# A change to a kernel

A Trainium2 kernel in raw Bass. Each change is traced through the code before it is run; then its result is given, and at the end why.

## The inputs

From the reference program:

~~~python
D_MODEL = 1024
BATCH = 1
SEQ = 1024
DEPTH = 2
N_MIXERS = 4
N_MEM = 256
EPS = 1e-6
ROPE_THETA = 10000.0
POS_OFFSET_MAX = 4096
CHUNK = 64
D_MIX = 768
XA_HEADS = 4
XA_HEAD_DIM = 64
D_XA = XA_HEADS * XA_HEAD_DIM
GLA_HEADS = 4
GLA_DK = D_MIX // 2 // GLA_HEADS
GLA_DV = D_MIX // GLA_HEADS
GLA_RANK = 16
GLA_GATE_NORM = 16.0
DIL_GROUPS = ((128, 1), (512, 4), (2048, 16))
DIL_HEADS = 4
DIL_HEAD_DIM = 128
DIL_BLOCK = 128
D_DIL = DIL_HEADS * DIL_HEAD_DIM
SSM_HEAD_DIM = 64
SSM_HEADS = D_MIX // SSM_HEAD_DIM
SSM_GROUPS = 2
SSM_STATE = 128
SSM_CONV = 4
HGRN_EXPAND = 128
HGRN_HEADS = D_MIX // HGRN_EXPAND
HGRN_DK = HGRN_EXPAND
HGRN_DV = D_MIX // HGRN_HEADS
D_FF = 2816
FFN_CONV = 3
kernel_name = "hybrid_interleaved_gla_dilated_ssd_hgrn2_block"
F32 = jnp.float32
~~~

The reference program's inputs, by name, type and shape:

~~~text
x: float32 [1, 1024, 1024]
mem: float32 [1, 256, 1024]
positions: int32 [1, 1024]
mem_norm: float32 [1024]
mix_norm: float32 [2, 1024]
xa_w_kv: float32 [2, 1024, 512]
xa_q_norm: float32 [2, 64]
xa_k_norm: float32 [2, 64]
ffn_norm: float32 [2, 1024]
ffn_w_up: float32 [2, 1024, 5632]
ffn_conv_w: float32 [2, 3, 5632]
ffn_conv_b: float32 [2, 5632]
ffn_w_down: float32 [2, 2816, 1024]
a_w_in: float32 [1024, 2576]
a_w_gate2: float32 [16, 384]
a_b_gate: float32 [384]
a_o_norm: float32 [192]
a_w_out: float32 [1024, 1024]
b_w_in: float32 [1024, 4864]
b_q_norm: float32 [128]
b_k_norm: float32 [128]
b_w_out: float32 [768, 1024]
c_w_in: float32 [1024, 2316]
c_conv_w: float32 [4, 1280]
c_conv_b: float32 [1280]
c_dt_bias: float32 [12]
c_a_log: float32 [12]
c_d: float32 [12]
c_norm: float32 [768]
c_w_out: float32 [1024, 1024]
d_w_in: float32 [1024, 3328]
d_lower_bounds: float32 [2, 768]
d_o_norm: float32 [128]
d_w_out: float32 [1024, 1024]
~~~

## The kernel

This version passes the check below. Parts that the changes do not touch are left out, as marked.

~~~python
import concourse.bass as bass
from concourse import mybir
from concourse.alu_op_type import AluOpType as ALU
import math
from contextlib import ExitStack
F32 = mybir.dt.float32
F32R = mybir.dt.float32r
ACT = mybir.ActivationFunctionType
AX = mybir.AxisListType
P = 128
D = 1024
SEQ = 1024
# ... lines 13 to 40 left out
def ffn_phase(nc, ph, psum, ident, neg_half, X, hT_hi, hT_lo, w_up, conv_w, conv_b, w_down, x_out, raws, next_gain=None, next_w=None):
    with ExitStack() as ctx:
        ctx.callback(nc.all_engine_barrier)
        def sb(name, shape, dt=F32):
            return ctx.enter_context(nc.sbuf_tensor(f"{ph}_{name}", shape, dt))
        def sem(name):
            return phase_semaphore(nc, ctx, f"{ph}_{name}")
# ... lines 48 to 88 left out
        def over_groups(eng, group):
# ... lines 90 to 94 left out
            group(GROUPS - 1, (GROUPS - 1) % 2, last=True)
# ... lines 96 to 99 left out
        def _(sp):
            def group(g, par, last=False):
# ... lines 102 to 125 left out
        def _(act):
            def high_up(n_slot, n):
                act.wait_ge(up_loaded[n_slot], n * 8 + (loaded_before[n_slot] - 8 * n_slot))
                nc.scalar.activation(up_hi[n_slot][:, :, :], up_raw[n_slot], ACT.Copy).then_inc(up_high, 1)
            def high_down(g):
# ... lines 131 to 133 left out
                nc.scalar.activation(down_hi[:, :, :], down_raw[:, :, :], ACT.Copy).then_inc(down_high, 1)
            def high_last_down():
                act.wait_ge(down_loaded, GROUPS * 16)
                for c in range(2):
                    nc.scalar.activation(last_down[0][c], down_raw[:, c, :], ACT.Copy).then_inc(down_high, 1)
# ... lines 139 to 141 left out
            def group(g, par, last=False):
                if not is_first(g):
                    high_down(g - 1)
                for c in range(2):
                    for j in range(2):
                        n = g * 4 + 2 * c + j
                        act.wait_ge(up_done, n + 1)
                        if not (last and c):
# ... lines 150 to 156 left out
                        if j == 1:
# ... lines 158 to 162 left out
                            nc.scalar.activation(act_hi[par][:, c, :], conv_out[0][:, :], ACT.Copy).then_inc(act_high, 1)
# ... lines 164 to 175 left out
        def _(dve):
# ... lines 177 to 198 left out
            def group(g, par, last=False):
                if not is_first(g):
                    low_down(g - 1)
                for c in range(2):
                    for j in range(2):
                        n = g * 4 + 2 * c + j
                        if not (last and c):
# ... lines 206 to 228 left out
                if not is_first(g):
                    add_group(g - 1, range(8, 12))
                    if last:
# ... lines 232 to 249 left out
        def _(pe):
# ... lines 251 to 256 left out
            def down_group(g, par, norm=None):
                pe.wait_ge(act_split, g * 2 + 2)
                pe.wait_ge(down_split, g + 1 if not (isinstance(g, int) and g == GROUPS - 1) else GROUPS + 1)
                for i in range(2 * TT):
# ... lines 261 to 263 left out
                    for c in range(2):
# ... lines 265 to 269 left out
                        last = split_matmul(nc, psum[:, 4 + i % 4, :], act_hi[par][:, c, tok], act_lo[par][:, c, tok],
                                            hi, lo, c == 0, c == 1)
                    last.then_inc(down_done, 1)
                    if norm and half and t >= LAG:
                        norm.pe(pe, t - LAG)
            def group(g, par, last=False):
# ... lines 276 to 308 left out
CHUNK = 64
# ... lines 310 to 313 left out
class Norm:
    def __init__(self, nc, ctx, ph, psum, pairs, ident, neg_half, plan, scaled_rows=None, gained_cols=None):
        self.nc, self.psum, self.pairs, self.ident, self.neg_half, self.plan = nc, psum, pairs, ident, neg_half, plan
        def sb(name, shape):
            return ctx.enter_context(nc.sbuf_tensor(f"{ph}_{name}", shape, F32))
        def sem(name):
            return phase_semaphore(nc, ctx, f"{ph}_{name}")
# ... lines 321 to 328 left out
        self.turned = sem("turned")
# ... lines 330 to 332 left out
    def act_square(self, act, t, rows):
        if t >= 2:
            act.wait_ge(self.turned, t - 1)
        self.nc.scalar.activation(self.scaled_rows[t % 2][:, :], rows, ACT.Square,
                                  accum_out=self.sums[:, t:t + 1]).then_inc(self.squared, 1)
    def act_scale(self, act, t, rows):
        act.wait_ge(self.rstd_ready, t + 1)
        self.nc.scalar.activation(self.scaled_rows[t % 2][:, :], rows, ACT.Copy, scale=self.rstd[:, t:t + 1]).then_inc(self.scaled, 1)
# ... lines 341 to 351 left out
    def pe(self, pe, t):
# ... lines 353 to 357 left out
        turn.then_inc(self.turned, 1)
    def dve_gain(self, dve, t):
        n = len(self.gained_cols)
        dve.wait_ge(self.turned, t + 1)
# ... lines 362 to 365 left out
    def act_high(self, act, t):
        act.wait_ge(self.gained, t + 1)
        self.nc.scalar.activation(self.plan[t][0], self.cols(t), ACT.Copy).then_inc(self.high, 1)
# ... lines 369 to 374 left out
class OutWeights:
    def __init__(self, nc, ctx, ph, chunks, w_out, raws, ahead):
        def sb(name):
            return ctx.enter_context(nc.sbuf_tensor(f"{ph}_{name}", [P, chunks, D], F32R, side="right"))
        self.nc, self.chunks, self.w, self.raws, self.ahead = nc, chunks, w_out, raws, ahead
        self.hi, self.lo = sb("w_hi"), sb("w_lo")
        self.high, self.split = (phase_semaphore(nc, ctx, f"{ph}_w_{n}") for n in ("high", "split"))
        self.before = list(raws.count)
# ... lines 383 to 390 left out
    def high_part(self, act, k):
        self.wait_loaded(act, k)
        self.nc.scalar.activation(self.hi[:, k, :], self.raws.tiles[k % 2][:, :], ACT.Copy).then_inc(self.high, 1)
# ... lines 394 to 407 left out
def out_phase(nc, ph, psum, ident, neg_half, XY, weights, x_dram, gain, out_hi, out_lo, w_up, stage=None):
    chunks, raws, w_split = weights.chunks, weights.raws, weights.split
    with ExitStack() as ctx:
        ctx.callback(nc.all_engine_barrier)
        def sb(name, shape, dt=F32):
            return ctx.enter_context(nc.sbuf_tensor(f"{ph}_{name}", shape, dt))
        def sem(name):
            return phase_semaphore(nc, ctx, f"{ph}_{name}")
# ... lines 416 to 451 left out
        def _(act):
            act.dma_start(gain_t[:, :], gain.rearrange("(d p) -> p d", p=P), allow_slow_non_contiguous=True).then_inc(gain_loaded, 16)
            def y_part(t):
# ... lines 455 to 457 left out
                nc.scalar.activation(y_hi[:, :, :], y_cols(t), ACT.Copy).then_inc(y_high, 1)
# ... lines 459 to 506 left out
        def _(pe):
# ... lines 508 to 517 left out
            for t in range(TT):
# ... lines 519 to 521 left out
                for half in range(2):
                    cols = slice(half * HALF, (half + 1) * HALF)
                    for k in range(chunks):
                        if t == 0 and half == 0:
                            pe.wait_ge(w_split, k + 1)
                        last = split_matmul(nc, psum[:, 2 * (t % 2) + half, :], y_hi[:, k, :], y_lo[:, k, :],
                                            w_hi[:, k, cols], w_lo[:, k, cols], k == 0, k == chunks - 1)
                    last.then_inc(summed, 1)
# ... lines 530 to 537 left out
class WeightSlots:
    def __init__(self, nc, ctx, name, width, early=None):
        def sb(n, dt=F32):
            return [ctx.enter_context(nc.sbuf_tensor(f"{name}_{n}{i}", [P, DC // 2, width], dt, side="right")) for i in range(2)]
# ... lines 542 to 545 left out
        self.split = phase_semaphore(nc, ctx, f"{name}_split")
# ... lines 547 to 549 left out
    def load(self, sp, s, w):
        S, kh = self.base + s, s % 2
        if S < 2 and self.early:
            return
        if S >= 2:
            sp.wait_ge(self.split, S - 1)
        sp.dma_start(self.raw[kh][:, :, 0:w.shape[1]], half_rows(w, kh)).then_inc(self.loaded[kh], 16)
    def wait_loaded(self, eng, s):
        S = self.base + s
        if S < 2 and self.early:
            eng.wait_ge(self.early.loaded[S], self.early.count[S])
        else:
            eng.wait_ge(self.loaded[s % 2], 16 * (S // 2 + (0 if self.early else 1)))
# ... lines 563 to 567 left out
    def high_part(self, act, s, w):
        raw, hi, lo = self.parts(s, w)
        self.wait_loaded(act, s)
        self.nc.scalar.activation(hi, raw, ACT.Copy).then_inc(self.high, 1)
# ... lines 572 to 590 left out
def project_phase(nc, ph, psum, ident, neg_half, blocks, slots, extra_loads=(), guest=None, saves=None,
# ... lines 592 to 607 left out
    with ExitStack() as ctx:
        ctx.callback(nc.all_engine_barrier)
        def sb(name, shape, dt=F32):
            return ctx.enter_context(nc.sbuf_tensor(f"{ph}_{name}", shape, dt))
        def sem(name):
            return phase_semaphore(nc, ctx, f"{ph}_{name}")
# ... lines 614 to 629 left out
        turned, turn_out = sem("turned"), sem("turn_out")
# ... lines 631 to 637 left out
        def _(sp):
# ... lines 639 to 647 left out
            if saves:
                upto = first_tile[saves[0] + 1]
                sp.wait_ge(free["act"], max(v for who, v in freed[:upto] if who == "act"))
                sp.wait_ge(turn_out, heads_before[upto])
# ... lines 652 to 661 left out
        def over_tiles(split, tile, turn, visit):
# ... lines 663 to 665 left out
            for b in range(len(blocks)):
                for group, last in groups_of(b):
                    for bt in before:
                        turn(*bt)
                    if last and b + 1 < len(blocks):
# ... lines 671 to 673 left out
                    if last and b + 1 < len(blocks):
# ... lines 675 to 680 left out
        def _(act):
# ... lines 682 to 684 left out
            def tile(b, t):
                blk, T = blocks[b], first_tile[b] + t
                n = blk["w"].shape[1]
                acc = psum[:, bank_of(b, t), 0:n]
                act.wait_ge(done, T + 1)
                if blk["kind"] == "heads":
                    H, dim = heads_before[T], blk["dim"]
# ... lines 692 to 696 left out
                else:
                    nc.scalar.activation(blk["dest"](t), acc, ACT.Silu if blk["kind"] == "gate" else ACT.Copy).then_inc(free["act"], 1)
            def turn(b, t):
                blk, T = blocks[b], first_tile[b] + t
                if blk["kind"] != "heads":
                    return
                H, n = heads_before[T], blk["w"].shape[1]
                act.wait_ge(turned, H + 1)
                for i, (dst, src) in enumerate(blk["dest"](t, psum[:, 6 + H % 2, 0:n])):
                    ins = nc.scalar.activation(dst, src, ACT.Copy)
                ins.then_inc(turn_out, 1)
# ... lines 708 to 723 left out
        def _(dve):
# ... lines 725 to 727 left out
            def tile(b, t):
                blk, T = blocks[b], first_tile[b] + t
                n = blk["w"].shape[1]
                acc = psum[:, bank_of(b, t), 0:n]
                if blk["kind"] == "gate":
                    dve.wait_ge(free["act"], freed[T][1])
# ... lines 734 to 738 left out
                H, dim = heads_before[T], blk["dim"]
                nh, buf = n // dim, rows if blk.get("rope") else roped[H % 3]
                dve.wait_ge(rstd_ready, H + 1)
                if H >= 3:
                    dve.wait_ge(turned, H - 2)
# ... lines 744 to 752 left out
                dve.wait_ge(link, links[0])
                half = dim // 2
                if extra_loads and links[0] == 1:
                    dve.wait_ge(extra_loaded, 16 * len(extra_loads))
                cos, sin = (x[:, t, :].unsqueeze(1).broadcast_to([P, nh, half]) for x in blk["rope"])
                x = buf[:, 0:n].rearrange("p (h two k) -> p h two k", two=2, k=half)
                o = roped[H % 3][:, 0:n].rearrange("p (h two k) -> p h two k", two=2, k=half)
                c = cross[:, 0:n].rearrange("p (h two k) -> p h two k", two=2, k=half)
                for two in range(2):
                    nc.vector.tensor_tensor(o[:, :, two, :], x[:, :, two, :], cos, ALU.mult)
                    ins = nc.vector.tensor_tensor(c[:, :, two, :], x[:, :, 1 - two, :], sin, ALU.mult)
                links[0] += 1
                ins.then_inc(link, 1)
                dve.wait_ge(link, links[0])
                nc.vector.tensor_tensor(o[:, :, 0, :], o[:, :, 0, :], c[:, :, 0, :], ALU.subtract)
                nc.vector.tensor_tensor(o[:, :, 1, :], o[:, :, 1, :], c[:, :, 1, :], ALU.add).then_inc(rows_ready, 1)
            over_tiles(split, tile, lambda b, t: None, lambda k: guest and guest.dve(dve, k))
        @block.tensor
        def _(pe):
            before = []
            def turns():
                for b, t in before:
                    blk, T = blocks[b], first_tile[b] + t
                    if blk["kind"] != "heads":
                        continue
                    H, n = heads_before[T], blk["w"].shape[1]
                    pe.wait_ge(rows_ready, H + 1)
                    if H >= 2:
                        pe.wait_ge(turn_out, H - 1)
                    for i in range(n // P):
                        ins = nc.tensor.transpose(psum[:, 6 + H % 2, i * P:(i + 1) * P],
                                                  roped[H % 3][:, i * P:(i + 1) * P], ident[:, :])
                    ins.then_inc(turned, 1)
            for b, blk in enumerate(blocks):
                n = blk["w"].shape[1]
                for g, (group, last_group) in enumerate(groups_of(b)):
                    G = first_group[b] + g
                    if G >= 2:
                        b2, tiles2 = all_groups[G - 2]
                        for who in ("act", "dve"):
                            upto = [v for w, v in freed[:first_tile[b2] + tiles2[-1] + 1] if w == who]
                            if upto:
                                pe.wait_ge(free[who], upto[-1])
                    for kh in range(2):
                        pe.wait_ge(slots.split, base + 2 * b + kh + 1)
                        for t in group:
                            for d in range(half_d):
                                dd = kh * half_d + d
                                last = split_matmul(nc, psum[:, bank_of(b, t), 0:n],
                                                    blk["pick"](blk["stat"][0], dd, t), blk["pick"](blk["stat"][1], dd, t),
                                                    w_hi[kh][:, d, 0:n], w_lo[kh][:, d, 0:n], dd == 0, dd == DC - 1)
                            if kh == 1:
                                last.then_inc(done, 1)
                        if kh == 0 and last_group:
                            last.then_inc(first_read, 1)
                        if kh == 0:
                            turns()
                    before[:] = [(b, t) for t in group]
            turns()
        slots.base += 2 * len(blocks)
        slots.ahead = 0
def attention_phase(nc, ph, psum, ident, units, stage=None, loads=(), load_unit=0, ahead=None, room=()):
    U = len(units)
    staged = TT * DIL_HEADS if stage is not None else 0
    with ExitStack() as ctx:
        ctx.callback(nc.all_engine_barrier)
        def sb(name, shape, dt=F32):
            return ctx.enter_context(nc.sbuf_tensor(f"{ph}_{name}", shape, dt))
        def sem(name):
            return phase_semaphore(nc, ctx, f"{ph}_{name}")
        S, T, O = 3, 2, 2
        spare = [x[:, i * 2 * P:(i + 1) * 2 * P] for x in room for i in range(D // (2 * P))]
        buffers = [spare[i] if i < len(spare) else sb(f"buffer{i}", [P, 2 * P])[:, :] for i in range(9)]
        masked, probs, probs_t = buffers[0:3], buffers[3:6], buffers[6:9]
        top = sb("top", [P, U])
        neg_top = sb("neg_top", [P, U])
        total = sb("total", [P, U])
        inv = sb("inv", [P, U])
        scored = sem("scored")
        topped = sem("topped")
# ... lines 833 to 839 stand in the diff
        logged, lse_done = sem("logged"), sem("lse_done")
        loaded = sem("loaded")
        block = ctx.enter_context(nc.Block())
        T_LAG, O_LAG = 2, 3
        @block.tensor
        def _(pe):
            for i in range(U + O_LAG):
                if i < U:
                    q, k, n = units[i][0:3]
                    if loads and i == load_unit:
                        pe.wait_ge(loaded, 16 * len(loads))
                    if i >= S:
                        pe.wait_ge(topped, i - S + 1)
                    nc.tensor.matmul(psum[:, i % S, 0:n], q, k, start=True, stop=True).then_inc(scored, 1)
                u = i - T_LAG
                if 0 <= u < U:
# ... lines 856 to 869 stand in the diff
                        ins = nc.tensor.matmul(psum[:, S + T + u % O, 0:v.shape[-1]], probs_t[u % 3][:, c * P:(c + 1) * P], v,
                                               start=c == 0, stop=c == len(vals) - 1)
                    ins.then_inc(mixed, 1)
        @block.vector
        def _(dve):
            for i in range(U + O_LAG):
                if i < U:
                    n, mask, scale = units[i][2], units[i][3], units[i][6]
                    dve.wait_ge(scored, i + 1)
                    if i >= 3:
                        dve.wait_ge(expd, i - 2)
                    nc.vector.tensor_tensor_reduce(masked[i % 3][:, 0:n], psum[:, i % S, 0:n], mask, 1.0, -3e38,
                                                   ALU.add, ALU.max, top[:, i:i + 1]).then_inc(topped, 1)
                    dve.wait_ge(topped, i + 1)
                    nc.vector.tensor_scalar(neg_top[:, i:i + 1], top[:, i:i + 1], -scale, None, ALU.mult).then_inc(negated, 1)
# ... lines 885 to 894 stand in the diff
                    nc.vector.scalar_tensor_tensor(stage.lse[:, :], top[:, 0:staged], units[0][6], total[:, 0:staged],
                                                   ALU.mult, ALU.add).then_inc(lse_done, 1)
        @block.scalar
        def _(act):
            for i in range(U + O_LAG):
                if i < U:
                    n, scale = units[i][2], units[i][6]
                    act.wait_ge(negated, i + 1)
                    if i >= 3:
# ... lines 904 to 909 stand in the diff
                    act.wait_ge(mixed, u + 1)
                    act.wait_ge(inverted, u + 1)
                    if u < staged and u % 4 == 0 and stage.before(u // 4):
                        act.wait_ge(stage.stored[u // 4 % 2], stage.before(u // 4))
                    nc.scalar.activation(out, psum[:, S + T + u % O, 0:w], ACT.Copy, scale=inv[:, u:u + 1]).then_inc(out_done, 1)
                if i == staged + T_LAG - 1 and staged:
                    act.wait_ge(inverted, staged)
                    nc.scalar.activation(total[:, 0:staged], total[:, 0:staged], ACT.Ln).then_inc(logged, 1)
        @block.sync
        def _(sp):
            for out, src in loads:
                sp.dma_start(out, src).then_inc(loaded, 16)
            if ahead is not None:
                for k in range(2 if staged else DC):
                    ahead.load_ahead(sp, k)
            if staged:
                for t in range(TT):
                    sp.wait_ge(out_done, 4 * t + 4)
                    stage.store(sp, t)
                    if ahead is not None and t % 2 == 1:
                        ahead.load_ahead(sp, 2 + t // 2)
                sp.wait_ge(lse_done, 1)
                stage.store_lse(sp)
        if ahead is not None:
            @block.gpsimd
            def _(pool):
                ahead.split_ahead(pool)
        if staged:
            stage.groups += 1
def gla_phase(nc, ph, psum, ident, neg_half, hT_hi, hT_lo, w_in, w_gate2, b_gate, V, Y, room):
    DK, DV, PAIRS, CH = GLA_DK, GLA_DV, SEQ // P, SEQ // CHUNK
    QK = 2 * DK
    with ExitStack() as ctx:
        ctx.callback(nc.all_engine_barrier)
        def sb(name, shape, dt=F32):
            return ctx.enter_context(nc.sbuf_tensor(f"{ph}_{name}", shape, dt))
        def sem(name):
            return phase_semaphore(nc, ctx, f"{ph}_{name}")
        w_raw = sb("w_raw", [P, DC, QK])
        w_hi, w_lo = sb("w_hi", [P, DC, QK], F32R), sb("w_lo", [P, DC, QK], F32R)
        rank = sb("rank", [GLA_RANK, SEQ])
        gate2 = sb("gate2", [GLA_RANK, GLA_HEADS * DK])
        bias = sb("bias", [DK, GLA_HEADS])
        keep = sb("keep", [DK, SEQ])
        z = room[0][0:DK, :]
        soft = sb("soft", [DK, SEQ])
        cum = room[1][0:DK, :]
        from_mid, to_last = soft, z
        q_mid, k_mid = sb("q_mid", [DK, SEQ]), sb("k_mid", [DK, SEQ])
        q_in, k_out = sb("q_in", [DK, SEQ]), sb("k_out", [DK, SEQ])
        chunk_decay = sb("chunk_decay", [DK, CH])
        decay = sb("decay", [DK, PAIRS])
        att = sb("att", [P, PAIRS, P])
        k_rows = sb("k_rows", [P, PAIRS, DK])
        state = sb("state", [DK, PAIRS, DV])
        squares = sb("squares", [P, 2, DV])
        sums, rstd = sb("sums", [P, PAIRS]), sb("rstd", [P, PAIRS])
        small_loaded = sem("small_loaded")
        w_loaded, w_high, w_split = sem("w_loaded"), sem("w_high"), sem("w_split")
        kept = sem("kept")
        projected = sem("projected")
        rank_ready = sem("rank_ready")
        copied = sem("copied")
        z_ready = sem("z_ready")
        softened = sem("softened")
        act_link, link = sem("act_link"), sem("dve_link")
        shifted = sem("shifted")
        expd = sem("expd")
        timed = sem("timed")
        factored = sem("factored")
        mixed = sem("mixed")
        masked = sem("masked")
        state_ready = sem("state_ready")
        squared, mean, rstd_ready = sem("squared"), sem("mean"), sem("rstd_ready")
        by_act, by_dve = sem("ring_freed_by_act"), sem("ring_freed_by_dve")
        PER_HEAD = [("att", "act")] * 2 + [("cross", "dve")] + [("keys", "act")] * 2 + [("delta", "state")] * 4 + [("out", "dve")] * 4
        ring = [("z", "act")] * 2
        q_sb, k_sb = (Y[0:DK, :, D_MIX + i * P:D_MIX + (i + 1) * P] for i in range(2))
        first_of, z_of = [], [0]
        for h in range(GLA_HEADS):
# ... lines 990 to 1032 left out
        def _(act):
            links = [0]
            def high(s):
# ... lines 1036 to 1039 left out
                nc.scalar.activation(w_hi[:, :, 0:n], w_raw[:, :, 0:n], ACT.Copy).then_inc(w_high, 1)
            def copy(h, i):
# ... lines 1042 to 1044 left out
                nc.scalar.activation((q_sb, k_sb)[i], psum[0:DK, 2 * i:2 * i + 2, :].rearrange("p b (c n) -> p (b c) n", n=P),
                                     ACT.Copy).then_inc(copied, 1)
            def gate(h):
                if h:
                    act.wait_ge(expd, 4 * h)
# ... lines 1050 to 1059 left out
            def factor(h, i):
                out, src, s, entries = ((q_mid, from_mid, 1, 2), (k_mid, from_mid, -1, 2), (k_out, to_last, 1, 5), (q_in, cum, 1, 13))[i]
                act.wait_ge(shifted, h + 1)
                if h:
                    act.wait_ge(mixed, mixes_before(first_of[h - 1] + entries))
                nc.scalar.activation(out[:, :], src[:, :], ACT.Exp, scale=s / 16.0).then_inc(expd, 1)
# ... lines 1066 to 1068 left out
            for half in range(2):
                nc.scalar.activation(rank[:, half * HALF:(half + 1) * HALF], psum[0:GLA_RANK, half, :], ACT.Copy).then_inc(rank_ready, 1)
# ... lines 1071 to 1077 left out
            for h in range(GLA_HEADS):
# ... lines 1079 to 1081 left out
                if h:
                    act.wait_ge(mixed, mixes_before(f))
                for i in range(2):
                    act.wait_ge(mixed, mixes_before(f + i) + 1)
                    nc.scalar.activation(att[:, 4 * i:4 * i + 4, :], bank(f + i).rearrange("p (c n) -> p c n", n=P), ACT.Copy).then_inc(by_act, 1)
# ... lines 1087 to 1090 left out
                for i in range(2):
                    act.wait_ge(mixed, mixes_before(f + 3 + i) + 1)
                    nc.scalar.activation(k_rows[:, 4 * i:4 * i + 4, :], bank(f + 3 + i)[:, 0:4 * DK].rearrange("p (c k) -> p c k", k=DK),
                                         ACT.Copy).then_inc(by_act, 1)
# ... lines 1095 to 1101 left out
                for p in range(PAIRS):
                    act.wait_ge(mixed, mixes_before(f + 9 + p // 2) + 1)
# ... lines 1104 to 1110 left out
        def _(dve):
# ... lines 1112 to 1120 left out
            def sums_of(h):
# ... lines 1122 to 1125 left out
                mid, last = (c[:, :, i:i + 1].broadcast_to([DK, CH, CHUNK]) for i in (CHUNK // 2 - 1, CHUNK - 1))
                nc.vector.tensor_tensor(from_mid[:, :].rearrange("p (c i) -> p c i", i=CHUNK), c, mid, ALU.subtract)
                nc.vector.tensor_tensor(to_last[:, :].rearrange("p (c i) -> p c i", i=CHUNK), last, c, ALU.subtract).then_inc(shifted, 1)
            def product(h, i):
                x, src = ((q_mid, q_sb), (k_mid, k_sb), (k_out, k_sb), (q_in, q_sb))[i]
                x = x[:, :].rearrange("p (c n) -> p c n", n=P)
                dve.wait_ge(expd, 4 * h + i + 1)
# ... lines 1133 to 1142 left out
            def cross_pair(h):
# ... lines 1144 to 1147 left out
                dve.wait_ge(mixed, mixes_before(f + 2) + 1)
# ... lines 1149 to 1153 left out
            def states(h):
                f = first_of[h]
                for p in range(PAIRS - 1):
                    delta = bank(f + 5 + p // 2)[0:DK, (p % 2) * DV:(p % 2 + 1) * DV]
                    dve.wait_ge(mixed, mixes_before(f + 5 + p // 2) + 1)
# ... lines 1159 to 1197 left out
        def _(pe):
# ... lines 1199 to 1220 left out
            def token_products(h):
                f = first_of[h]
                pe.wait_ge(timed, 4 * h + 2)
                for i in range(2):
# ... lines 1225 to 1228 left out
                    mm.then_inc(mixed, 1)
# ... lines 1230 to 1234 left out
                mm.then_inc(mixed, 1)
            def state_changes(h):
                f = first_of[h]
                pe.wait_ge(factored, h + 1)
                for i in range(2):
# ... lines 1240 to 1243 left out
                    mm.then_inc(mixed, 1)
                for p in range(PAIRS - 1):
# ... lines 1246 to 1251 left out
                    if p % 2 or p == PAIRS - 2:
                        mm.then_inc(mixed, 1)
            def outputs(h):
                f = first_of[h]
                pe.wait_ge(masked, h + 1)
                for p in range(PAIRS):
# ... lines 1258 to 1265 left out
                    if p % 2:
                        mm.then_inc(mixed, 1)
# ... lines 1268 to 1283 left out
class Merge:
    def __init__(self, nc, ctx, ph, stage, Y):
        def sb(name, shape):
            return ctx.enter_context(nc.sbuf_tensor(f"{ph}_{name}", shape, F32))
        def sem(name):
            return phase_semaphore(nc, ctx, f"{ph}_{name}")
# ... lines 1290 to 1293 left out
        self.logs_loaded, self.link, self.expd = sem("logs_loaded"), sem("link"), sem("expd")
# ... lines 1295 to 1305 left out
    def act_exp(self, act):
        act.wait_ge(self.link, 3)
        self.nc.scalar.activation(self.logs[:, :, :, :], self.logs[:, :, :, :], ACT.Exp).then_inc(self.expd, 1)
# ... lines 1309 to 1312 left out
    def dve_weights(self, dve):
# ... lines 1314 to 1320 left out
        dve.wait_ge(self.expd, 1)
# ... lines 1322 to 1339 left out
                self.chain(dve, ins)
        ins.then_inc(self.added, 1)
class Rope:
    def __init__(self, nc, ctx, positions, inv_freq, room, cos_d, sin_d):
        HD = DIL_DIM // 2
        def sb(name, shape, dt=F32):
            return ctx.enter_context(nc.sbuf_tensor(f"rope_{name}", shape, dt))
        def sem(name):
            return phase_semaphore(nc, ctx, f"rope_{name}")
        self.nc, self.positions, self.inv_freq, self.drams = nc, positions, inv_freq, (sin_d, cos_d)
        self.pos_i, self.pos = sb("pos_i", [P, TT], mybir.dt.int32), sb("pos", [P, TT])
        self.freq = sb("freq", [P, HD])
        self.turns, self.angle, *self.tables = [room[:, :, i * HD:(i + 1) * HD] for i in range(4)]
        self.loaded, self.link, self.reduced = sem("loaded"), sem("link"), sem("reduced")
        self.sined, self.stored = sem("sined"), sem("stored")
    def load(self, sp, s):
        if s == 2:
            sp.dma_start(self.pos_i[:, :], self.positions[0, :].rearrange("(t p) -> p t", p=P),
                         allow_slow_non_contiguous=True).then_inc(self.loaded, 16)
            sp.dma_start(self.freq[:, :], self.inv_freq.partition_broadcast(P)).then_inc(self.loaded, 16)
    def store(self, sp):
        for i, dram in enumerate(self.drams):
            sp.wait_ge(self.sined, i + 1)
            sp.dma_start(dram.rearrange("p (t k) -> p t k", t=TT), self.tables[i]).then_inc(self.stored, 16)
        sp.wait_ge(self.stored, 16 * 2)
    def act(self, act, k):
        if k != 1:
            return
        for i, out in enumerate(self.tables):
            act.wait_ge(self.reduced, i + 1)
            self.nc.scalar.activation(out[:, :, :], out[:, :, :], ACT.Sin).then_inc(self.sined, 1)
    def dve(self, dve, k):
        if k != 0:
            return
        nc, angle, turns, pos = self.nc, self.angle, self.turns, self.pos
        links = [0]
        def chain(ins):
            ins.then_inc(self.link, 1)
            links[0] += 1
            dve.wait_ge(self.link, links[0])
        two_pi = 2 * math.pi
        parts, left = [], two_pi
        for bits in (5, 13, 21):
            parts.append(math.floor(left * 2 ** bits) / 2 ** bits)
            left -= parts[-1]
        parts.append(left)
        ROUND = 1.5 * 2 ** 23
        dve.wait_ge(self.loaded, 32)
        chain(nc.vector.tensor_copy(pos[:, :], self.pos_i[:, :]))
        for shift, out in zip((0.0, math.pi / 2), self.tables):
            for t in range(TT):
                ins = nc.vector.tensor_scalar(angle[:, t, :], self.freq[:, :], pos[:, t:t + 1], None, ALU.mult)
            chain(ins)
            chain(nc.vector.tensor_scalar(turns[:, :, :], angle[:, :, :], 1 / two_pi, shift / two_pi, ALU.mult, ALU.add))
            chain(nc.vector.tensor_scalar(turns[:, :, :], turns[:, :, :], ROUND, ROUND, ALU.add, ALU.subtract))
            for part in parts:
                chain(nc.vector.scalar_tensor_tensor(angle[:, :, :], turns[:, :, :], -part, angle[:, :, :], ALU.mult, ALU.add))
            chain(nc.vector.tensor_scalar(angle[:, :, :], angle[:, :, :], shift, 3.1415925, ALU.add, ALU.min))
            ins = nc.vector.tensor_scalar(out[:, :, :], angle[:, :, :], -3.1415925, None, ALU.max)
            ins.then_inc(self.reduced, 1)
            dve.wait_ge(self.reduced, 1 if out is self.tables[0] else 2)
class Constants:
    def __init__(self, nc, ctx, ident, neg_half, band, split, zeros, keys0):
        self.nc, self.ident, self.neg_half, self.band, self.mask, self.zeros, self.keys0 = nc, ident, neg_half, band, split, zeros, keys0
        self.done = phase_semaphore(nc, ctx, "constant_done")
        self.parity = phase_semaphore(nc, ctx, "constant_parity")
        self.apart = ctx.enter_context(nc.sbuf_tensor("apart", [P, P], mybir.dt.int32))
        self.steps = 0
    def step(self, pool, ins):
        ins.then_inc(self.done, 1)
        self.steps += 1
        pool.wait_ge(self.done, self.steps)
    def select(self, pool, x, op, fill, base, pattern, channel):
        self.step(pool, self.nc.gpsimd.affine_select(out=x, in_=x, compare_op=op, fill=fill, base=base, pattern=pattern,
                                                     channel_multiplier=channel))
    def first(self, pool):
        memset = self.nc.gpsimd.memset
        self.step(pool, memset(self.ident[:, :], 0.0))
        self.select(pool, self.ident[:, :], ALU.not_equal, 1.0, 0, [[-1, P]], 1)
        self.step(pool, memset(self.neg_half[:, :], -0.5))
# ... lines 1420 to 1433 stand in the diff
        dve.wait_ge(self.done, self.apart_step)
        self.nc.vector.tensor_scalar(self.apart[:, :], self.apart[:, :], 1, None, ALU.bitwise_and).then_inc(self.parity, 1)
        dve.wait_ge(self.parity, 1)
        self.nc.vector.tensor_scalar(self.mask[:, :], self.apart[:, :], NEG, None, ALU.mult).then_inc(self.parity, 1)
def start_phase(nc, psum, ident, neg_half, band, split, zeros, keys0, broadcasts, mem, x, X, scratch, mem_norm, mix_norm,
                mem_hi, mem_lo, hT_hi, hT_lo, slots, next_w):
    with ExitStack() as ctx:
        ctx.callback(nc.all_engine_barrier)
        gains = [ctx.enter_context(nc.sbuf_tensor(f"{n}_gain", [P, DC], F32)) for n in ("mem", "x")]
        tiles = N_MEM // P + TT
        loaded = [phase_semaphore(nc, ctx, f"rows_loaded{i}") for i in range(tiles)]
        gains_loaded = phase_semaphore(nc, ctx, "start_gains_loaded")
        broadcast = phase_semaphore(nc, ctx, "start_broadcast")
        flat = scratch.rearrange("p t n -> p (t n)")
        room = [flat[:, i * D:(i + 1) * D] for i in range(6)]
        rows = room[0:2] + [X[:, t, :] for t in range(TT)]
        constants = Constants(nc, ctx, ident, neg_half, band, split, zeros, keys0)
        norm = Norm(nc, ctx, "start", psum, (0, 2), ident, neg_half,
                    norm_plan(mem_hi, mem_lo, gains[0], N_MEM // P) + norm_plan(hT_hi, hT_lo, gains[1]),
                    room[2:4], [r.rearrange("p (d n) -> p d n", d=DC) for r in room[4:6]])
        SPLIT_AT = 5
        block = ctx.enter_context(nc.Block())
        @block.sync
        def _(sp):
            for n in range(tiles):
                src, t = (mem, n) if n < 2 else (x, n - 2)
                sp.dma_start(rows[n], src[t * P:(t + 1) * P, :]).then_inc(loaded[n], 16)
                if n == SPLIT_AT - 1:
                    for s in range(2):
                        slots.load(sp, s, next_w)
            for out, row in broadcasts:
                sp.dma_start(out, row.partition_broadcast(P)).then_inc(broadcast, 16)
            sp.wait_ge(broadcast, 16 * len(broadcasts))
        @block.scalar
        def _(act):
            for out, row in zip(gains, (mem_norm, mix_norm)):
                act.dma_start(out[:, :], row.rearrange("(d p) -> p d", p=P), allow_slow_non_contiguous=True).then_inc(gains_loaded, 16)
            for t in range(tiles):
                act.wait_ge(loaded[t], 16)
                norm.act_square(act, t, rows[t])
                if t >= 2:
                    norm.act_high(act, t - 2)
                norm.act_scale(act, t, rows[t])
                if t == SPLIT_AT:
                    for s in range(2):
                        slots.high_part(act, s, next_w)
            norm.act_high(act, tiles - 2)
            norm.act_high(act, tiles - 1)
        @block.gpsimd
        def _(pool):
# ... lines 1484 to 1491 stand in the diff
            for t in range(tiles):
                norm.pe(pe, t)
        @block.vector
        def _(dve):
            dve.wait_ge(gains_loaded, 32)
            for t in range(tiles):
# ... lines 1498 to 1504 stand in the diff
                        slots.low_part(dve, s, next_w)
            norm.dve_low(dve, tiles - 2)
            norm.dve_low(dve, tiles - 1)
        slots.ahead = 2
class Stage:
    def __init__(self, nc, ctx, outs, lses):
        self.outs, self.lses = outs, lses
        self.tile = [ctx.enter_context(nc.sbuf_tensor(f"stage{i}", [P, D_DIL], F32)) for i in range(2)]
        self.lse_tiles = [ctx.enter_context(nc.sbuf_tensor(f"stage_lse{g}", [P, TT * DIL_HEADS], F32)) for g in range(len(outs))]
        self.stored = [phase_semaphore(nc, ctx, f"stage_stored{i}") for i in range(2)]
        self.lse_stored = phase_semaphore(nc, ctx, "stage_lse_stored")
        self.groups = 0
    @property
    def lse(self):
        return self.lse_tiles[self.groups]
    def before(self, t):
        return 16 * (self.groups * TT // 2 + t // 2)
    def rows(self, dram, t):
        r = min(DILATIONS[self.groups], SEQ // P)
        per = SEQ // r // P
        return dram.rearrange("(a r) c -> r a c", r=r)[t // per, (t % per) * P:(t % per + 1) * P, :]
    def store(self, sp, t):
        sp.dma_start(self.rows(self.outs[self.groups], t), self.tile[t % 2][:, :]).then_inc(self.stored[t % 2], 16)
    def store_lse(self, sp):
        r = min(DILATIONS[self.groups], SEQ // P)
        q = TT // r
        lse = self.lse[:, :].rearrange("p (r q h) -> p r q h", r=r, q=q)
        rows = self.lses[self.groups].rearrange("(q p r) h -> p r q h", p=P, r=r)
        for i in range(q):
            sp.dma_start(rows[:, :, i, :], lse[:, :, i, :]).then_inc(self.lse_stored, 16)
    def wait_all(self, eng):
        for sem in self.stored:
            eng.wait_ge(sem, self.before(0))
        eng.wait_ge(self.lse_stored, 16 * sum(TT // min(r, SEQ // P) for r in DILATIONS))
def save_phase(nc, ph, pairs):
    with ExitStack() as ctx:
        ctx.callback(nc.all_engine_barrier)
        saved = phase_semaphore(nc, ctx, f"{ph}_saved")
        block = ctx.enter_context(nc.Block())
        @block.sync
        def _(sp):
            for out, src in pairs:
                sp.dma_start(out, src).then_inc(saved, 16)
            sp.wait_ge(saved, 16 * len(pairs))
def build(nc, a, out):
    with ExitStack() as ctx:
        def sb(name, shape, dt=F32, c=ctx):
            return c.enter_context(nc.sbuf_tensor(name, shape, dt))
        psum = ctx.enter_context(nc.psum_tensor("psum", [P, BANKS, HALF], F32))
        ident, neg_half = sb("ident", [P, P]), sb("neg_half", [P, TT])
        band, split, zeros = sb("band", [P, 2 * P]), sb("split", [P, P]), sb("zeros", [P, 2 * P])
        xa_gain = [[sb(f"xa_{n}_gain{i}", [P, XA_DIM]) for n in "qk"] for i in range(2)]
        o_gain = sb("o_gain", [P, GLA_DV])
        dil_gain = [sb("dil_q_gain", [P, DIL_DIM]), sb("dil_k_gain", [P, DIL_DIM])]
        hT_hi, hT_lo = sb("hT_hi", [P, DC, SEQ], F32R), sb("hT_lo", [P, DC, SEQ], F32R)
        XY = sb("XY", [P, TT, D])
        raws = RawPair(nc, ctx)
        def dram(name, shape):
            return nc.dram_tensor(name, shape, F32, kind="Internal").ap()
        x2 = dram("x_layer1", [SEQ, D])
        keys_d = [dram(f"mem_keys{i}", [P, XA_HEADS * N_MEM]) for i in range(2)]
        vals_d = [dram(f"mem_values{i}", [P, 2 * D_XA]) for i in range(2)]
        rope_d = [dram(f"rope_table_{n}", [P, TT * DIL_DIM // 2]) for n in ("cos", "sin")]
        outs_d = [dram(f"group_out{g}", [SEQ, D_DIL]) for g in range(3)]
        lses_d = [dram(f"group_lse{g}", [SEQ, DIL_HEADS]) for g in range(3)]
        def plain(x, d, t):
            return x[:, d, t * P:(t + 1) * P]
        def xa_dest(xqT):
            def dest(t, src):
                return [(xqT[:, :, t * P:(t + 1) * P], src.rearrange("p (a n) -> p a n", n=P))]
            return dest
        def xa_units(q_of, keys, vals, base):
            return [(q_of(h, t), keys[:, h, :], N_MEM, zeros[:, :],
                     [vals[:, c, h * XA_DIM:(h + 1) * XA_DIM] for c in range(2)],
                     XY[:, t, base + h * XA_DIM:base + (h + 1) * XA_DIM], float(XA_DIM) ** -0.5) for t in range(TT) for h in range(XA_HEADS)]
        def xa_keys(i, c):
            return sb(f"xa_keys{i}", [P, XA_HEADS, N_MEM], F32, c), sb(f"xa_values{i}", [P, 2, D_XA], F32, c)
        def xa_loads(i, keys, vals):
            return [(keys[:, :, :].rearrange("p h n -> p (h n)"), keys_d[i]), (vals[:, :, :].rearrange("p h n -> p (h n)"), vals_d[i])]
        def tokens(x, t, r):
# ... lines 1585 to 1596 left out
        with ExitStack() as c:
            xqT = sb("xqT0", [P, 2, SEQ], F32, c)
            with ExitStack() as c2:
# ... lines 1600 to 1611 left out
                with ExitStack() as c3:
# ... lines 1613 to 1616 left out
                    start_phase(nc, psum, ident, neg_half, band, split, zeros, [k[:, :, :] for k in keys],
# ... lines 1618 to 1653 left out
        with ExitStack() as c:
            cos, sin = sb("cos", [P, TT, DIL_DIM // 2], F32, c), sb("sin", [P, TT, DIL_DIM // 2], F32, c)
            rope_loads = [(x[:, :, :].rearrange("p t k -> p (t k)"), d) for x, d in zip((cos, sin), rope_d)]
            qT, kT = (sb(f"dil_{n}T", [P, DIL_HEADS, SEQ], F32, c) for n in "qk")
# ... lines 1658 to 1670 left out
            for g, r in enumerate(DILATIONS):
# ... lines 1672 to 1677 left out
                with ExitStack() as c2:
# ... lines 1679 to 1683 left out
                    units = []
                    for t in range(TT):
                        for h in range(DIL_HEADS):
                            k, n, first = keys_of(kT[:, h, :], t, r)
                            mask = split[:, :] if r == 16 else band[:, 2 * P - n:2 * P]
                            units.append((tokens(qT[:, h, :], t, r), k, n, mask,
# ... lines 1690 to 1692 left out
                    if g == 0:
                        keys, vals = xa_keys(1, c2)
                        loads = xa_loads(1, keys, vals)
                        units += xa_units(lambda h, t: XQ[:, t, h // 2 * P:(h // 2 + 1) * P], keys, vals, D_DIL)
                    attention_phase(nc, f"da{g}", psum, ident, units, stage, loads, TT * DIL_HEADS,
# ... lines 1698 to 1722 left out
~~~

## The check

Each version is built for the chip and then run in the instruction-level simulator with its race detector on. The run must end, and the outputs must be finite and agree with the reference within bounds. A version can fail by a data race, a semaphore race, a deadlock, NaN or inf, wrong values, a read of memory that it has not written, or a refusal by the build. The simulator fills memory that was never written with NaN and refuses most reads of bytes that still belong to an earlier tile. The race detector takes semaphore waits and drains, with what follows from them, as order. Queue order serves between TensorE's matmuls and transposes, except in the row-tile case below; on another engine it does not order a compute instruction's write after an earlier compute instruction's read, whatever the distance. It also counts as data races, when nothing orders them, two engines on one PSUM bank and 32-partition quadrant, reads included; two matmuls from different row tiles of one tiling mode into one bank and quadrant; and two Pool instructions in which different Q7 cores both read or both write the same 16 partitions, the cores being counted from each operand's start partition. A wait on an engine's compute instruction covers its earlier compute instructions. Most reads of SBUF or PSUM bytes last written under another tensor's name are refused, padding included.

## Change 1, to the kernel above

~~~diff
--- before.py
+++ after.py
@@ -833,7 +833,7 @@
         negated = sem("negated")
         expd = sem("expd")
         turned = sem("turned")
-        turn_out = sem("turn_out")
+        turn_out = [sem(f"turn_out{i}") for i in range(2)]
         mixed = sem("mixed")
         inverted = sem("inverted")
         out_done = sem("out_done")
@@ -856,14 +856,14 @@
                     n = units[u][2]
                     pe.wait_ge(expd, u + 1)
                     if u >= T:
-                        pe.wait_ge(turn_out, u - T + 1)
+                        pe.wait_ge(turn_out[u % 2], (u - T) // 2 + 1)
                     for c in range(n // P):
                         ins = nc.tensor.transpose(psum[:, S + u % T, c * P:(c + 1) * P], probs[u % 3][:, c * P:(c + 1) * P], ident[:, :])
                     ins.then_inc(turned, 1)
                 u = i - O_LAG
                 if 0 <= u < U:
                     n, vals = units[u][2], units[u][4]
-                    pe.wait_ge(turn_out, u + 1)
+                    pe.wait_ge(turn_out[u % 2], u // 2 + 1)
                     if u >= O:
                         pe.wait_ge(out_done, u - O + 1)
                     for c, v in enumerate(vals):
@@ -885,10 +885,12 @@
                 u = i - T_LAG
                 if 0 <= u < U:
                     n = units[u][2]
-                    dve.wait_ge(turned, u + 1)
-                    if u >= 3:
+                    if u % 2 == 0:
+                        dve.wait_ge(turned, u + 1)
+                    if u >= 3 and u % 2 == 0:
                         dve.wait_ge(mixed, u - 2)
-                    nc.vector.tensor_copy(probs_t[u % 3][:, 0:n], psum[:, S + u % T, 0:n]).then_inc(turn_out, 1)
+                    if u % 2 == 0:
+                        nc.vector.tensor_copy(probs_t[u % 3][:, 0:n], psum[:, S + u % T, 0:n]).then_inc(turn_out[0], 1)
                     nc.vector.reciprocal(inv[:, u:u + 1], total[:, u:u + 1]).then_inc(inverted, 1)
                 if i == staged + T_LAG and staged:
                     dve.wait_ge(logged, 1)
@@ -904,6 +906,13 @@
                         act.wait_ge(turned, i - 2)
                     nc.scalar.activation(probs[i % 3][:, 0:n], masked[i % 3][:, 0:n], ACT.Exp, bias=neg_top[:, i:i + 1],
                                          scale=scale, accum_out=total[:, i:i + 1]).then_inc(expd, 1)
+                u = i - T_LAG
+                if 0 <= u < U and u % 2:
+                    n = units[u][2]
+                    act.wait_ge(turned, u + 1)
+                    if u >= 3:
+                        act.wait_ge(mixed, u - 2)
+                    nc.scalar.activation(probs_t[u % 3][:, 0:n], psum[:, S + u % T, 0:n], ACT.Copy).then_inc(turn_out[1], 1)
                 u = i - O_LAG
                 if 0 <= u < U:
                     w, out = units[u][4][0].shape[-1], units[u][5]
@@ -1420,14 +1429,16 @@
         for k in self.keys0:
             self.step(pool, memset(k, 0.0))
         self.first_steps = self.steps
-    def rest(self, pool):
-        memset, band, mask, apart = self.nc.gpsimd.memset, self.band[:, :], self.mask[:, :], self.apart[:, :]
+    def masks(self, pool):
+        memset, band, apart = self.nc.gpsimd.memset, self.band[:, :], self.apart[:, :]
         self.step(pool, memset(self.zeros[:, :], 0.0))
         self.step(pool, memset(band, 0.0))
         self.select(pool, band, ALU.is_ge, NEG, 0, [[1, 2 * P]], -1)
         self.select(pool, band, ALU.is_ge, NEG, P, [[-1, 2 * P]], 1)
         self.step(pool, self.nc.gpsimd.iota(apart, pattern=[[-1, P]], base=2 * P, channel_multiplier=1))
         self.apart_step = self.steps
+    def last(self, pool):
+        mask = self.mask[:, :]
         pool.wait_ge(self.parity, 2)
         self.select(pool, mask, ALU.is_ge, NEG, 0, [[-1, P]], 1)
     def dve(self, dve):
@@ -1484,8 +1495,9 @@
             constants.first(pool)
             for t in range(tiles):
                 norm.pool(pool, t)
-                if t == 4:
-                    constants.rest(pool)
+                if t == 3:
+                    constants.masks(pool)
+            constants.last(pool)
         @block.tensor
         def _(pe):
             pe.wait_ge(constants.done, 2)
@@ -1498,7 +1510,7 @@
                 if t >= 2:
                     norm.dve_low(dve, t - 2)
                 norm.dve_gain(dve, t)
-                if t == 4:
+                if t == 6:
                     constants.dve(dve)
                 if t == SPLIT_AT:
                     for s in range(2):
~~~

### Trace

**1. The hunks, in order.**
- Hunk 1: `turn_out` becomes a list of two semaphores, so each attention phase holds one more.
- Hunk 2 (PE): the transpose into bank 3 + u%2 waits on `turn_out[u % 2]` at (u-2)//2+1. The mixing matmul waits on `turn_out[u % 2]` at u//2+1.
- Hunk 3 (DVE): the `turned` wait, the `mixed` wait and the copy to `probs_t[u % 3]` now run only for even u. `reciprocal(inv[u], total[u])` still runs for every u.
- Hunk 4 (ACT): for odd u = i-2, ACT waits `turned` and `mixed`, then copies bank 4 to `probs_t[u % 3]` and increments `turn_out[1]`.
- Hunks 5 to 7: `rest` is split into `masks`, run after Pool's tile 3, and `last`, run after all Pool tiles. DVE's `constants.dve` moves from t == 4 to t == 6.

**2. Counts of the split semaphore.**
Unit 0 brings `turn_out[0]` to 1, unit 2 to 2, unit 4 to 3. Units 1, 3 and 5 do the same for `turn_out[1]`. The transpose of u=2 waits `[0]` >= 1 (unit 0), u=3 waits `[1]` >= 1 (unit 1), and u=31 waits `[1]` >= 15 (unit 29, the fifteenth odd unit). The mixing matmul of u=31 waits `[1]` >= 16, which is unit 31. Each semaphore has one incrementing engine, so no wait can be met by a different increment.

**3. Can `probs_t` be overwritten too early, now that its writers alternate?**
Slot 0 is written by u=0 (DVE), u=3 (ACT), u=6 (DVE). Before u=3, ACT runs `act.wait_ge(mixed, u - 2)`, which is mixed >= 1, the matmul of unit 0. That matmul had waited for `turn_out[0]` >= 1, DVE's write of unit 0. Both the earlier read and the earlier write are therefore ordered before ACT's write. u=6 takes mixed >= 4, the matmul of unit 3, which had waited `turn_out[1]` >= 2. This holds for the middle trips too.

**4. PSUM banks.**
Scores use banks 0 to 2, transposes 3 and 4, outputs 5 and 6. Bank 3 is now read only by DVE and bank 4 only by ACT. ACT reads bank 4 after `turned` >= u+1, and PE rewrites it for u+2 after `turn_out[1]`. ACT's output reads touch banks 5 and 6 and follow `mixed` >= u+1. No pair on one bank is left open. The new operand is fp32 PSUM to an SBUF buffer through ScalarE, which may read PSUM.

**5. Can the new ACT wait close a cycle?**
At i=5, u=3, ACT waits turned >= 4 and mixed >= 1. PE's transpose of unit 3 is at PE trip 5 and needs expd >= 4 (ACT trip 3) and `turn_out[1]` >= 1 (ACT trip 3). Before that, PE trip 4 needs `turn_out[1]` >= 1 for the mixing of unit 1, again ACT trip 3. Its score of unit 5 needs topped >= 3, from DVE trip 2. The output part of ACT trip 5 needs mixed >= 3 and inverted >= 3. Mixing unit 2 needs `turn_out[0]` >= 2 from DVE trip 4 and out_done >= 1 from ACT trip 3. All of these are earlier trips, so there is no cycle. In the tail the score and exp parts fall away and these same waits remain.

**6. What went with the DVE wait that became conditional?**
Removed for odd u: `dve.wait_ge(turned, u + 1)` and, for u >= 3, `dve.wait_ge(mixed, u - 2)`. The copy no longer runs there, but `nc.vector.reciprocal(inv[:, u:u + 1], total[:, u:u + 1])` does. `total[:, u]` is written by ACT's Exp through `accum_out=total[:, i:i + 1]`, which increments `expd`. Formerly `turned` >= u+1 carried that order, because PE's transpose had waited `expd` >= u+1. Question: does another DVE wait cover it for odd u?

**7. DVE trip i=3, u=1.**
The reciprocal needs expd >= 2. DVE's own waits in this trip are:
- `scored` >= 4.
- `expd` >= i-2 = 1, which covers unit 0 only.
- `topped` >= 4, raised by DVE itself.

Indirect order: the score of unit 3 at PE trip 3 precedes that trip's transpose. What PE had waited by then is topped >= 1 and, from trip 2, expd >= 1 for unit 0. `scored` >= 4 thus brings only expd >= 1. From DVE trip 2 (u=0), `turned` >= 1 again brings expd >= 1. Nothing brings expd >= 2. Exp of unit 1 waits only negated >= 2 on ACT, so its accumulator write and DVE's read of `total[:, 1]` are unordered.

**8. A middle trip and the last.**
At i=9, u=7, the needed value is expd >= 8. The direct wait is expd >= 7, `scored` >= 10 follows PE trip 8 with expd >= 7, and trip 8's `turned` >= 7 gives 7. It is one short every time. For a U of 32, at i=33, u=31, the branch `if i < U` is false, so there is no wait before the reciprocal. DVE trip 32 gave turned >= 31, hence expd >= 31, while 32 is needed. The defect recurs for every odd unit.

**9. Does a later wait rescue the read?**
Trip 4 waits `turned` >= 3, but that stands after the reciprocal of unit 1. ACT's `inverted` wait orders ACT's output after the reciprocal, not Exp before it. The DVE line run from `negated` to `reciprocal` is fully printed, so no unseen wait stands between.

**10. What would the values be?**
If Exp is late, `total[:, 1]` is not yet written by it. Typically DVE does a reduction over unit 3 and a scaling first, so the bytes may well be right in one run. The missing order does not depend on that.

**11. Constants.**
`masks` runs after Pool tile 3 and its `step` waits count `done` upward as before. DVE at t=6 waits `apart_step`, computes `apart`, then `mask`, raising `parity` to 2. `last` waits parity >= 2 after all Pool tiles. `norm.pool` is left out. Pool's `masks` waits on nothing from DVE, and DVE's t=6 needs only Pool work placed after tile 3. `last` blocks no later Pool tile, and `ctx.callback(nc.all_engine_barrier)` covers its completion. This part closes.

**12. Weighing.**
The one fault found is the read of `total[:, u]` by DVE for odd u, against ACT's accumulator write. It is present on every schedule and starts with unit 1 of the first attention phase. Stale data would need an unlucky timing, so it ranks below. The forecast is a data race on `total`.

Verdict before the run: it fails with a data race (chance of passing: 4 in 100).

### Result

The version failed with a data race.

~~~text
RaceCondition: Single-core race (core 0)
READ(xa0_total) without proper synchronization with prior op WRITE(xa0_total) which is Activation instruction #257, but this READ is only synchronized with Activation instructions through #256.
Prior Instruction I-4215 : ACT Activation wait:S[xa0_negated]>=2 out=[dt.float32@xa0_buffer4_set:[[256, 128], [1, 256]], dt.float32@xa0_total_set+1:[[32, 128], [1, 1]]] in=[dt.float32@xa0_buffer1_set:[[256, 128], [1, 256]], dt.float32@xa0_neg_top_set+1:[[32, 128], [1, 1]], 0.125, 0] func=ActivationFunctionType.Exp  update:S[xa0_expd]++1
Current Instruction I-3995 : DVE Reciprocal out=[dt.float32@xa0_inv_set+1:[[32, 128], [1, 1]]] in=[dt.float32@xa0_total_set+1:[[32, 128], [1, 1]]]  update:S[xa0_inverted]++1
~~~

## Trying a fix

Step 7 of the trace found it: I-3995 is the `reciprocal` of unit 1 reading `xa0_total+1`, I-4215 the Exp waiting `negated` >= 2. Activation #257 is that Exp, #256 the last one ordered. A DVE wait for `expd` >= u+1 before `reciprocal` supplies the order.

~~~diff
--- before.py
+++ after.py
@@ -892,4 +892,5 @@
                     if u % 2 == 0:
                         nc.vector.tensor_copy(probs_t[u % 3][:, 0:n], psum[:, S + u % T, 0:n]).then_inc(turn_out[0], 1)
+                    dve.wait_ge(expd, u + 1)
                     nc.vector.reciprocal(inv[:, u:u + 1], total[:, u:u + 1]).then_inc(inverted, 1)
                 if i == staged + T_LAG and staged:
~~~

`expd` rises once per unit, so u+1 means that the Exp of unit u has written `total`. DVE trip u+2 then waits on ACT trip u, whose `negated` came from DVE trip u, so no cycle arises; for even u the wait is redundant. `probs_t`, `masked` and the banks keep their waits. What remains is a fault hidden behind the first stop, in a later attention phase, which the printed counts make unlikely. Chance of passing: 93 in 100.

The patched version passed the check.

The pass confirms that the order from Exp to `reciprocal` was the only thing the check found missing; the patched version was not run on a chip. The patch cures the fault and gives up no part of the change. The wait repeats what `turned` already brings for even units and, as the hindsight counts, what `scored` already brings for most odd ones; unit 1 and the last unit of a phase need it. The constants hunks and the `turn_out` split passed together with it, none tested alone. No other printed place needs mending.

## Why change 1 failed

Before the change, `dve.wait_ge(turned, u + 1)` stood before every `reciprocal` and brought the Exp's order to DVE through PE, whose transpose had waited `expd` >= u+1. The wait looked like part of the copy, but the read of `total` lived on it too. By the Trainium skill's architecture overview, engines run in parallel and synchronize only through semaphores. A chip has the same missing order and could invert a stale or unfinished sum; whether timing would expose it is not run.

The trace in hindsight. Steps 6 and 7 decided it: they listed the waits that left with the odd copy, then counted `expd` for the reciprocal of u=1. Recounted, trip 3 gives 1 where 2 is needed, and for a U of 32 the trip i=33 gives 31 where 32 is needed. The `turn_out` counts 15 and 16 for u=31 also hold. Step 8 is false in its count for i=9, in "It is one short every time" and in "The defect recurs for every odd unit". It left out the mixing of unit 5 at PE trip 8, which waits `turn_out[1]` >= 3. ACT raises that count at its trip 7, after the Exp of unit 7, so `scored` >= 10 brings `expd` >= 8 to DVE, and the reciprocal of u=7 is ordered. The same path orders every odd unit from 3 on while i < U: the PE trip before the score has mixed unit u-2, whose copy stands after the Exp of unit u on ACT. At unit 1 no odd unit has been mixed yet, and at the last unit DVE no longer waits on `scored`; with U at 32 or 64 the race is left at these two units. Step 11 leaned on `norm.pool`, which is left out; the patched version keeps the constants hunks and the `turn_out` split, so its pass settles those doubts for the check, along with the bank and cycle questions of steps 4 and 5. Step 10's guess about values stays not run.

To carry over. When work for alternate units moves to another engine and its wait becomes conditional, check every instruction left on the old engine for orders it took from that wait, directly or through a third engine, and that no other wait brings; here `total` by way of `turned` and `expd`.
